# A change to a kernel

A Trainium2 kernel in Tile. Each change is traced through the code before it is run; then its result is given, and at the end why.

## The inputs

From the reference program:

~~~python
D_MODEL = 1024
BATCH = 1
SEQ = 1024
DEPTH = 1
FFN_HIDDEN = 2816
FFN_RESIDUAL_WEIGHT = 0.5
MLA_HEADS = 8
MLA_NOPE_DIM = 64
MLA_ROPE_DIM = 32
MLA_V_DIM = 64
Q_LORA_RANK = 192
KV_LORA_RANK = 128
ROPE_THETA = 10000.0
MAX_POS_OFFSET = 1024
FOX_HEADS = 8
FOX_HEAD_DIM = 64
FOX_WIDTH = FOX_HEADS * FOX_HEAD_DIM
FOX_BF_MIN = 1.0
FOX_BF_MAX = 6.0
MLA_WIDTH = MLA_HEADS * MLA_V_DIM
Q_BLOCK = 128
RMS_EPS = 1e-6
IN_SPLIT_SIZES = (Q_LORA_RANK, KV_LORA_RANK, MLA_ROPE_DIM,
                  FOX_WIDTH, FOX_WIDTH, FOX_WIDTH, FOX_HEADS,
                  D_MODEL, D_MODEL)
IN_WIDTH = sum(IN_SPLIT_SIZES)
kernel_name = "hybrid_mla_fox_macaron_gated"
_drawn_inputs = setup_inputs
def setup_inputs(seed: int = 0) -> dict:
    key = jax.random.key(seed)
    ks = iter(jax.random.split(key, 40))
    f32 = jnp.float32
    def w(shape, fan_in):
        return jax.random.normal(next(ks), (DEPTH,) + shape, f32) * (fan_in ** -0.5)
    def gain(*shape):
        return 1.0 + 0.02 * jax.random.normal(next(ks), (DEPTH,) + shape, f32)
    x = jax.random.normal(next(ks), (BATCH, SEQ, D_MODEL), f32)
    offsets = jax.random.randint(next(ks), (BATCH, 1), 0, MAX_POS_OFFSET, dtype=jnp.int32)
    positions = (offsets + jnp.arange(SEQ, dtype=jnp.int32)[None, :]).astype(jnp.int32)
    return {
        "x": x,
        "positions": positions,
        "ffn1_norm": gain(D_MODEL),
        "ffn1_w_gate": w((D_MODEL, FFN_HIDDEN), D_MODEL),
        "ffn1_w_up": w((D_MODEL, FFN_HIDDEN), D_MODEL),
        "ffn1_w_down": w((FFN_HIDDEN, D_MODEL), FFN_HIDDEN),
        "mix_norm": gain(D_MODEL),
        "w_in": w((D_MODEL, IN_WIDTH), D_MODEL),
        "mla_q_lat_norm": gain(Q_LORA_RANK),
        "mla_w_qb": w((Q_LORA_RANK, MLA_HEADS * (MLA_NOPE_DIM + MLA_ROPE_DIM)), Q_LORA_RANK),
        "mla_kv_lat_norm": gain(KV_LORA_RANK),
        "mla_w_kvb": w((KV_LORA_RANK, MLA_HEADS * (MLA_NOPE_DIM + MLA_V_DIM)), KV_LORA_RANK),
        "mla_q_nope_gain": gain(MLA_NOPE_DIM),
        "mla_q_rope_gain": gain(MLA_ROPE_DIM),
        "mla_k_nope_gain": gain(MLA_NOPE_DIM),
        "mla_k_rope_gain": gain(MLA_ROPE_DIM),
        "fox_q_gain": gain(FOX_HEAD_DIM),
        "fox_k_gain": gain(FOX_HEAD_DIM),
        "fox_b_f": jax.random.uniform(next(ks), (DEPTH, FOX_HEADS), f32, FOX_BF_MIN, FOX_BF_MAX),
        "w_branch_mla": w((MLA_WIDTH, D_MODEL), MLA_WIDTH),
        "w_branch_fox": w((FOX_WIDTH, D_MODEL), FOX_WIDTH),
        "b_gate": 0.02 * jax.random.normal(next(ks), (DEPTH, 2, D_MODEL), f32),
        "w_o": w((D_MODEL, D_MODEL), D_MODEL),
        "ffn2_norm": gain(D_MODEL),
        "ffn2_w_gate": w((D_MODEL, FFN_HIDDEN), D_MODEL),
        "ffn2_w_up": w((D_MODEL, FFN_HIDDEN), D_MODEL),
        "ffn2_w_down": w((FFN_HIDDEN, D_MODEL), FFN_HIDDEN),
    }
def setup_inputs(seed=0):
    import zlib
    import numpy as np
    out = dict(_drawn_inputs(seed))
    spreads = {}
    factors = {'ffn1_norm': 6.41,
     'mix_norm': 8.0,
     'mla_q_lat_norm': 8.0,
     'mla_kv_lat_norm': 8.0,
     'mla_q_nope_gain': 8.0,
     'mla_q_rope_gain': 8.0,
     'mla_k_nope_gain': 8.0,
     'mla_k_rope_gain': 8.0,
     'fox_q_gain': 8.0,
     'fox_k_gain': 8.0,
     'b_gate': 35.22,
     'ffn2_norm': 7.414}
    for name, (base, spread) in spreads.items():
        noise = np.random.default_rng([zlib.crc32(name.encode()), seed]).standard_normal(out[name].shape)
        drawn = base * np.exp(spread * noise) if base else spread * noise
        out[name] = __import__('jax').numpy.asarray(drawn.astype(out[name].dtype))
    for name, factor in factors.items():
        out[name] = (out[name] * factor).astype(out[name].dtype)
    return out
~~~

## The kernel

This version passes the check below. Parts that the changes do not touch are left out, as marked.

~~~python
from contextlib import contextmanager
import numpy as np
import concourse.bass as bass
import concourse.tile as tile
from concourse import mybir
from concourse.masks import make_causal_mask, make_identity, make_upper_triangular
F32 = mybir.dt.float32
F32R = mybir.dt.float32r
BF16 = mybir.dt.bfloat16
I32 = mybir.dt.int32
AF = mybir.ActivationFunctionType
ALU = mybir.AluOpType
AX = mybir.AxisListType
P = 128
T = 1024
NT = T // P
D = 1024
KD = D // P
HID = 2816
NH = HID // P
HEADS = 8
HD = 64
RD = 32
RH = RD // 2
QLAT = 192
KVLAT = 128
LATW = QLAT + KVLAT + RD + HEADS
QHD = HD + RD
EPS = 1e-6
MASK = -3.0e38
HALF = 512
C_FQ = QLAT + KVLAT + RD
C_FK = C_FQ + HEADS * HD
C_FV = C_FK + HEADS * HD
C_FL = C_FV + HEADS * HD
C_GM = C_FL + HEADS
C_GF = C_GM + D
class Layer:
    def __init__(self, tc, ins, out):
        self.tc = tc
        self.nc = tc.nc
        self.i = ins
        self.out = out
        self.bcount = 0
    def psa(self, name="psa"):
        return self.ps.tile([P, 1024], F32, tag="a", bufs=2, name=name)
    def psb(self, name="psb"):
        return self.ps.tile([P, 512], F32, tag="b", bufs=3, name=name)
    def psg(self, name="psg"):
        return self.ps.tile([P, 512], F32, tag="g", bufs=1, name=name)
    def psbg(self):
        self.bcount = (self.bcount + 1) % 4
        return self.psg() if self.bcount == 3 else self.psb()
    def slot(self, tag, dt=F32):
        bufs = {"u": 4, "v": 2, "act": 2, "wd": 2}[tag]
        return self.big.tile([P, 4096], dt, tag=tag, bufs=bufs, name="s_" + tag)
    def rsqrt(self, ss, inv_n):
        nc = self.nc
        n = ss.shape[1]
        a = self.sm.tile([P, 24], F32, tag="rs_a", bufs=2, name="rs_a")[:, :n]
        y = self.sm.tile([P, 24], F32, tag="rs_y", bufs=2, name="rs_y")[:, :n]
        t = self.sm.tile([P, 24], F32, tag="rs_t", bufs=2, name="rs_t")[:, :n]
# ... lines 63 to 69 left out
    def rsqrt1(self, ss, inv_n):
        nc = self.nc
        a, y, t, r = (self.sm.tile([P, 1], F32, tag="r1" + c, bufs=3, name="r1" + c) for c in "aytr")
        v = nc.vector
        v.tensor_scalar(out=a, in0=ss, scalar1=-0.5 * inv_n, scalar2=-0.5 * EPS, op0=ALU.mult, op1=ALU.add)
        nc.scalar.activation(y, ss, AF.Abs_reciprocal_sqrt, bias=self.eps, scale=inv_n)
        v.tensor_scalar(out=t, in0=y, scalar1=y, scalar2=a, op0=ALU.mult, op1=ALU.mult)
        v.tensor_scalar(out=r, in0=t, scalar1=1.5, scalar2=y, op0=ALU.add, op1=ALU.mult)
        return r
    @contextmanager
    def in_order(self, *engines):
# ... lines 81 to 86 left out
        for i in traced[start:]:
# ... lines 88 to 90 left out
            if e in prev:
                self.tc.add_manual_dep(
# ... lines 93 to 97 left out
    def follow(self, name):
        self.tc.add_manual_dep(
            self.nc.cur_bb.bb.instructions[-1], name,
            mybir.DependencyInfo(mybir.DependencyClass.NoSync, mybir.DependencyReason.DATA),
            reason="follow",
        )
    def mm3(self, out, lh, ll, rh, rl, start, stop):
        mm = self.nc.tensor.matmul
        mm(out, lhsT=lh, rhs=rh, start=start, stop=False)
        mm(out, lhsT=lh, rhs=rl, start=False, stop=False)
        mm(out, lhsT=ll, rhs=rh, start=False, stop=stop)
    def split_sb(self, hi, lo, src):
        self.nc.scalar.copy(hi, src)
        self.nc.vector.tensor_tensor(out=lo, in0=src, in1=hi, op=ALU.subtract)
    def run(self):
        tc = self.tc
        with tc.tile_pool(name="cst", bufs=1) as self.cst, \
                tc.tile_pool(name="sm", bufs=2) as self.sm, \
                tc.tile_pool(name="big", bufs=1) as self.big, \
                tc.tile_pool(name="ring", bufs=1) as self.ring, \
                tc.tile_pool(name="dram", bufs=1, space=bass.MemoryType.DRAM) as self.dram, \
                tc.tile_pool(name="ps", bufs=1, space=bass.MemoryType.PSUM) as self.ps:
            self.layer()
    def layer(self):
# ... lines 122 to 125 left out
        gc = self.ring.tile([KD, P], F32, tag="y", bufs=2, name="gc")
# ... lines 127 to 135 left out
        def tail(t):
            if t < 0:
                mix["g"] = self.gain("mix_norm")
                lat["w"] = self.in_weights("lat", None)
                return
            self.norm_tile(mix, t)
            if t >= 2:
                self.lat_tile(lat["w"], mix, t - 2)
# ... lines 144 to 155 left out
        ws.append(self.wo_weights(1, "v"))
        norm2 = self.norm_begin(x, self.gain("ffn2_norm"), ("act", "wd"), junk_y=True)
        first = [self.col_split(l) for l in self.ffn_loads("ffn2", 0)]
        for n in range(2):
# ... lines 160 to 166 left out
        def tail2(t):
            if t >= 0:
                cut = (0, HALF, D) if t == NT - 1 else (0, D)
                for e, f in zip(cut, cut[1:]):
                    self.nc.sync.dma_start(self.out[0][t * P:(t + 1) * P, e:f], x[t // 4][:, t % 4, e:f])
        self.ffn(x, norm2, "ffn2", "v", "u", first, tail2)
    def start(self, norm, loads, gc):
        ET = mybir.EngineType
        nc = self.nc
        diag = self.ring.tile([P, NT, P], F32, tag="atp", bufs=2, name="diag")
        ready = lambda t: self.norm_parts(norm, t, diag[:, t, :] if "vvvvvvvv"[t] == "d" else None, "vvvvvvvv"[t])
        self.g1 = self.cst.tile([P, KD, 1], F32, name="g1")
        with self.in_order(ET.Activation, ET.DVE, ET.PE):
            warm = self.psg("warm")
            for k in range(20):
                nc.tensor.transpose(warm[:, (k % 4) * P:(k % 4 + 1) * P], self.ident, self.ident)
            (s0, t0, c0), (s1, t1, c1), (s2, t2, c2), (s3, t3, c3) = (ready(t) for t in range(4))
            def gain():
                pc = self.psb("pgain")
                nc.tensor.transpose(pc[:, :KD], gc, self.ident[:KD, :KD])
                nc.vector.tensor_copy(self.g1[:, :, 0], pc[:, :KD])
            box = []
            pg, pu = self.psbg(), self.psbg()
            pair = slice(0, 256)
            a, b = (lambda o=o, k=k: self.high(o, box[k], norm["hi"][0], pair) for k, o in enumerate((pg, pu)))
            def w():
                for k in range(4):
                    nc.tensor.transpose(warm[:, (k % 4) * P:(k % 4 + 1) * P], self.ident, self.ident)
            w0 = lambda: box.append(self.col_split(loads[0], gain=self.g1, eng=nc.gpsimd, low=None))
            w1 = lambda: box.append(self.col_split(loads[1], gain=self.g1, eng=nc.gpsimd, low=None))
            for f in (s0, gain, t0, s1, t1, s2, c0, t2, s3, c1, w0, a, w1, t3, b, c2, c3):
                f()
            return self.first_half(norm, box, [ready(t) for t in range(4, NT)], (pg, pu))
    def first_half(self, norm, first, parts, begun=None):
# ... lines 201 to 203 left out
        hi, lo = hT[0][0], hT[1][0]
        cols = slice(256 if begun else 0, HALF)
        a, b = (lambda o=o, w=w: self.high(o, w, hi, cols) for o, w in ((pg, first[0]), (pu, first[1])))
        (ca, cb), (da, db) = (self.low(o, w, hi, lo) for o, w in ((pg, first[0]), (pu, first[1])))
# ... lines 208 to 216 left out
        return first, (pg, pu)
    def high(self, o, w, hi, cols=slice(0, HALF)):
        for k in range(KD):
            self.nc.tensor.matmul(
                o[:, cols], lhsT=w[0][:, k, :], rhs=hi[:, k, cols], start=k == 0 and cols.start == 0, stop=False
            )
    def low(self, o, w, hi, lo):
        def first():
            for k in range(KD):
                self.nc.tensor.matmul(o, lhsT=w[1][:, k, :], rhs=hi[:, k, :], start=False, stop=False)
        def second():
            for k in range(KD):
                self.nc.tensor.matmul(o, lhsT=w[0][:, k, :], rhs=lo[:, k, :], start=False, stop=k == KD - 1)
        return first, second
    def constants(self):
        nc = self.nc
        c = self.cst
        self.ident = c.tile([P, P], F32, name="ident")
        make_identity(nc, self.ident)
        self.eps = c.tile([P, 1], F32, name="eps")
        nc.gpsimd.memset(self.eps, EPS)
        warm = self.sm.tile([P, 1], F32, tag="ss", bufs=4, name="warm")
        nc.scalar.activation(warm, self.eps, AF.Abs_reciprocal_sqrt)
        d = self.dram
        self.xd = d.tile([T, D], F32, name="xd")
        self.latd = d.tile([NT, P, LATW], F32, name="latd")
        self.ad = d.tile([HEADS, 4, T], F32, name="ad")
        self.bd = d.tile([HEADS, 4, T], F32, name="bd")
        self.gd = d.tile([2, KD, P, T], F32, name="gd")
        self.fd = d.tile([2, 2, 4, P, T], F32, name="fd")
        self.mn = d.tile([2, 2, HEADS, HD, T], F32, name="mn")
        self.mr = d.tile([2, HEADS, RD, T], F32, name="mr")
        self.mk = d.tile([2, RD, T], F32, name="mk")
        self.vd = d.tile([2, NT, P, HEADS * P], F32, name="vd")
        self.rd = d.tile([2, 4, 2, T], F32, name="rd")
        self.atd = d.tile([2, 4, P, T], F32, name="atd")
    def constants2(self):
        nc = self.nc
        c = self.cst
        i = self.i
        self.maskb = c.tile([P, P], BF16, name="maskb")
        make_causal_mask(nc, self.maskb, mask_val=MASK)
        cols = c.tile([P, 8], F32, name="cols")
        self.halfpi, self.gq, self.gk, self.gqm, self.gkm = (cols[:, k:k + 1] for k in range(5))
        nc.gpsimd.memset(cols, 1.0)
        nc.gpsimd.memset(self.halfpi, float(np.float32(np.pi / 2)))
        for j in range(2):
            nc.sync.dma_start(self.gq[j * HD:(j + 1) * HD, :], i["fox_q_gain"].rearrange("a d -> d a"))
            nc.sync.dma_start(self.gk[j * HD:(j + 1) * HD, :], i["fox_k_gain"].rearrange("a d -> d a"))
            nc.sync.dma_start(self.gqm[j * HD:(j + 1) * HD, :], i["mla_q_nope_gain"].rearrange("a d -> d a"))
            nc.sync.dma_start(self.gkm[j * HD:(j + 1) * HD, :], i["mla_k_nope_gain"].rearrange("a d -> d a"))
        nc.vector.tensor_scalar(out=self.gq, in0=self.gq, scalar1=HD ** -0.5, scalar2=None, op0=ALU.mult)
        nc.vector.tensor_scalar(out=self.gqm, in0=self.gqm, scalar1=QHD ** -0.5, scalar2=None, op0=ALU.mult)
        self.bg = c.tile([P, 2, KD], F32, name="bg")
        for s in range(2):
            nc.sync.dma_start(self.bg[:, s, :], i["b_gate"][0, s].rearrange("(k p) -> p k", p=P))
        nc.vector.tensor_scalar(out=self.bg, in0=self.bg, scalar1=0.5, scalar2=None, op0=ALU.mult)
        f = self.sm.tile([4, P], F32, tag="self", bufs=1, name="self")
        one = self.sm.tile([2, HD], F32, tag="selo", bufs=1, name="selo")
        nc.gpsimd.memset(f, 0.0)
        nc.gpsimd.memset(one, 0.5)
        nc.sync.dma_start(f[0:2, :HD], one)
        nc.sync.dma_start(f[2:4, HD:], one)
        self.sel = c.tile([4, P], F32R, name="sel")
        nc.vector.tensor_copy(self.sel, f)
    def load_x(self, x, src, tiles):
        for t in tiles:
            self.nc.sync.dma_start(x[t // 4][:, t % 4, :], src[t * P:(t + 1) * P, :])
    def gain(self, name):
        g = self.ring.tile([P, D], F32, tag="atp", bufs=2, name="gain")
        self.nc.sync.dma_start(g, self.i[name].partition_broadcast(P)[:, 0, :])
        return g
    def norm_begin(self, x, g, tags, junk_y=False, spill=None):
        return dict(x=x, g=g, tags=tags, junk_y=junk_y, spill=spill, hi=[], lo=[])
    def norm_tile(self, st, t):
        for part in self.norm_parts(st, t):
            part()
    def norm_parts(self, st, t, diag=None, how=None):
        nc = self.nc
        hi, lo = st["hi"], st["lo"]
        if t % 4 == 0:
            for l in (hi, lo):
                l.append(self.slot(st["tags"][t // 4], F32R).rearrange("p (k n) -> p k n", k=KD))
        s = slice((t % 4) * P, (t % 4 + 1) * P)
        xt = st["x"][t // 4][:, t % 4, :]
        h, l = hi[-1][:, :, s], lo[-1][:, :, s]
        box = {}
        def scale():
# ... lines 305 to 308 left out
            else:
                y = self.ring.tile([P, D], F32, tag="y", bufs=2, name="y")
            box["y"] = y
            ss = self.sm.tile([P, 1], F32, tag="ss", bufs=4, name="ss")
# ... lines 313 to 321 left out
            elif how:
                {"v": nc.vector, "p": nc.gpsimd}[how].tensor_scalar(out=y, in0=xt, scalar1=r, scalar2=None, op0=ALU.mult)
            else:
                nc.vector.scalar_tensor_tensor(out=y, in0=xt, scalar=r, in1=st["g"], op0=ALU.mult, op1=ALU.mult)
        def transpose():
            ps = box["ps"] = self.psa().rearrange("p (k n) -> p k n", k=KD)
            for k in range(KD):
                yk = box["y"][:, k * P:(k + 1) * P]
                if diag is not None:
                    nc.tensor.matmul(ps[:, k, :], lhsT=yk, rhs=diag, start=True, stop=True)
                else:
                    nc.tensor.transpose(ps[:, k, :], yk, self.ident)
        def split():
            nc.scalar.copy(h, box["ps"])
            nc.vector.tensor_tensor(out=l, in0=box["ps"], in1=h, op=ALU.subtract)
        return scale, transpose, split
    def col_load(self, pieces):
        nc = self.nc
        st = self.ring.tile([P, 8, P], F32, tag="stg", bufs=2, name="stg")
        k0 = 0
        for src in pieces:
            nk = src.shape[1]
            nc.sync.dma_start(st[:, k0:k0 + nk, :], src)
            k0 += nk
        return st, k0
    def col_split(self, loaded, low=None, gain=None, eng=None):
        st, k0 = loaded
        if gain is not None:
            (eng or self.nc.gpsimd).tensor_tensor(
                out=st, in0=st, in1=gain.broadcast_to([P, KD, P]), op=ALU.mult
            )
        hi = self.ring.tile([P, 8, P], F32R, tag="whi", bufs=2, name="whi")
        lo = self.ring.tile([P, 8, P], F32R, tag="wlo", bufs=2, name="wlo")
        nc = self.nc
        nc.scalar.copy(hi[:, :k0], st[:, :k0])
        (low or nc.vector).tensor_tensor(out=lo[:, :k0], in0=st[:, :k0], in1=hi[:, :k0], op=ALU.subtract)
        return hi, lo
    def col_block(self, pieces):
        return self.col_split(self.col_load(pieces))
    def col_tile(self, w):
        return self.col_block([w.rearrange("(k p) n -> p k n", p=P)])
    def proj_half(self, o, wb, hT, n, ks=range(KD)):
        (wh, wl), (hi, lo) = wb, hT
        for k in ks:
            self.mm3(o, wh[:, k, :], wl[:, k, :], hi[n][:, k, :], lo[n][:, k, :], k == 0, k == KD - 1)
    def proj_T(self, wb, hT):
        ps = self.psa()
        for n in range(2):
            self.proj_half(ps[:, n * HALF:(n + 1) * HALF], wb, hT, n)
        return ps
    def ffn_loads(self, name, j, which=("gate", "up")):
        return [
            self.col_load([self.i[f"{name}_w_{s}"][0][:, j * P:(j + 1) * P].rearrange("(k p) n -> p k n", p=P)])
            for s in which
        ]
    def ffn(self, x, norm, name, atag, wtag, first, tail, gain=None):
# ... lines 378 to 380 left out
        CH = 2
        pend = None
        for c in range(NH // CH + 1):
            cur = None
            if c < NH // CH:
                act = self.slot(atag, F32R).rearrange("p (j s n) -> p j s n", j=CH, s=2)
                wds = self.slot(wtag, F32R).rearrange("p (j s n) -> p j s n", j=CH, s=2)
                for jj in range(CH):
                    j = c * CH + jj
                    if j == 0:
                        for n in range(2):
                            s = slice(n * HALF, (n + 1) * HALF)
                            blocks, (pg, pu) = first
                            if n == 1:
# ... lines 395 to 401 left out
                            a = self.ring.tile([P, HALF], F32, tag="y", bufs=2, name="a0")
# ... lines 403 to 410 left out
                    a = self.ring.tile([P, T], F32, tag="y", bufs=2, name="a")
# ... lines 412 to 415 left out
                for jj in range(CH):
                    j = c * CH + jj
                    st = self.ring.tile([P, D], F32, tag="stg", bufs=2, name="stgd")
# ... lines 419 to 443 left out
    def rope_tables(self, cos, sin, tmp):
        nc = self.nc
        v = nc.vector
        sm = self.sm
        inv = (10000.0 ** (-np.arange(RH) / RH)).astype(np.float32)
        fr = sm.tile([P, RH], F32, tag="fr", bufs=1, name="fr")
        for i in range(RH):
            nc.gpsimd.memset(fr[:, i:i + 1], float(inv[i]))
        pi = sm.tile([P, NT], I32, tag="pi", bufs=1, name="pi")
        nc.sync.dma_start(pi, self.i["positions"][0].rearrange("(t p) -> p t", p=P))
        pf = sm.tile([P, NT], F32, tag="pf", bufs=1, name="pf")
# ... lines 455 to 478 left out
    def rotate(self, dst, src, tabs, t):
        v = self.nc.vector
        nh = src.shape[1]
        tmp = self.sm.tile([P, HEADS, RH], F32, tag="rot", bufs=1, name="rot")[:, :nh, :]
# ... lines 483 to 488 left out
        v.tensor_tensor(out=d1, in0=x1, in1=c1, op=ALU.mult)
        v.tensor_tensor(out=d1, in0=d1, in1=tmp, op=ALU.subtract)
        v.tensor_tensor(out=tmp, in0=x1, in1=s1, op=ALU.mult)
        v.tensor_tensor(out=d2, in0=x2, in1=c2, op=ALU.mult)
        v.tensor_tensor(out=d2, in0=d2, in1=tmp, op=ALU.add)
    def in_weights(self, name, c0):
        nc = self.nc
# ... lines 496 to 499 left out
        for kk in range(KD // 2):
            ks = slice(2 * kk, 2 * kk + 2)
            st = self.ring.tile([P, 2, n], F32, tag="stg", bufs=2, name="stgi")
            if name == "lat":
                nc.sync.dma_start(st[:, :, :C_FQ], w_in[:, ks, :C_FQ])
                nc.sync.dma_start(st[:, :, C_FQ:], w_in[:, ks, C_FL:C_FL + HEADS])
            else:
                nc.sync.dma_start(st, w_in[:, ks, c0:c0 + n])
            nc.scalar.copy(wh[:, ks, :], st)
            nc.gpsimd.tensor_tensor(out=wl[:, ks, :], in0=st, in1=wh[:, ks, :], op=ALU.subtract)
        return wh, wl
    def in_tile(self, ps, w, hT, t, ks=range(KD)):
        (wh, wl), (hh, hl) = w, hT
        s = slice((t % 4) * P, (t % 4 + 1) * P)
        for k in ks:
            self.mm3(
                ps, hh[t // 4][:, k, s], hl[t // 4][:, k, s], wh[:, k, :], wl[:, k, :], k == 0, k == KD - 1,
            )
    def lat_tile(self, w, norm, t):
        ps = self.psbg()[:, :LATW]
        self.in_tile(ps, w, (norm["hi"], norm["lo"]), t)
        la = self.ring.tile([P, LATW], F32, tag="y", bufs=2, name="lat")
        self.nc.scalar.copy(la, ps)
        self.nc.sync.dma_start(self.latd[t], la)
    def in_proj(self, hT, gates):
        nc = self.nc
        groups = (("q", C_FQ), ("k", C_FK), ("v", C_FV))
        due = {}
        def stages(gen, at):
            for h in at:
                due.setdefault(h, []).append(lambda g=gen: next(g, None))
        for m in range(NT):
# ... lines 532 to 535 left out
        for h in range(2 * 3 * NT):
            gi, t, half = h // (2 * NT), h // 2 % NT, h % 2
            name, c0 = groups[gi]
            if t == 0 and half == 0:
                w = self.in_weights(name, c0)
                if gi == 0:
                    self.mla_weights()
            if half == 0:
                ps = self.psb("psin")
            self.in_tile(ps, w, hT, t, range(4 * half, 4 * half + 4))
            if half == 1:
                if name == "v":
                    vt = self.ring.tile([P, HEADS, P], F32R, tag="y", bufs=2, name="vtf")
# ... lines 549 to 561 left out
    def split_v(self, dst, src):
        nc = self.nc
        flat = dst.rearrange("p h c -> p (h c)").rearrange("p (g c) -> p g c", c=2 * P)
        s4 = src.rearrange("p (g j) d -> p g j d", j=2)
        for j in range(2):
            h = flat[:, :, j * 192:j * 192 + HD]
            l = flat[:, :, HD + j * HD:2 * HD + j * HD]
            nc.scalar.copy(h, s4[:, :, j, :])
            nc.vector.tensor_tensor(out=l, in0=s4[:, :, j, :], in1=h, op=ALU.subtract)
    def fox_qk(self, t, ps, name):
        nc = self.nc
        which, g = (0, self.gq) if name == "q" else (1, self.gk)
        yy = self.ring.tile([P, 2, HEADS, HD], F32, tag="y", bufs=2, name="qk")
# ... lines 575 to 577 left out
        ss = self.sm.tile([P, HEADS], F32, tag="ss8", bufs=2, name="ss8")
        nc.vector.tensor_reduce(out=ss, in_=sq, op=ALU.add, axis=AX.X)
        r = self.rsqrt(ss, 1.0 / HD)
        nc.vector.tensor_tensor(out=y, in0=src, in1=r.unsqueeze(2).broadcast_to([P, HEADS, HD]), op=ALU.mult)
# ... lines 582 to 584 left out
        for p in range(4):
            nc.tensor.transpose(pt[:, p * P:(p + 1) * P], yf[:, p * P:(p + 1) * P], self.ident)
        sp = self.ring.tile([P, 2, HALF], F32R, tag="atp", bufs=2, name="qks")
        nc.scalar.activation(sp[:, 0, :], pt, AF.Copy, scale=g)
# ... lines 589 to 596 left out
    def forget(self):
        nc = self.nc
        v = nc.vector
        N = NT * HEADS
        w = self.ring.tile([P, 8, N], F32, tag="stg", bufs=2, name="fg")
# ... lines 602 to 604 left out
        fb = self.sm.tile([P, HEADS], F32, tag="fb", bufs=1, name="fb")
        nc.sync.dma_start(fb, self.i["fox_b_f"].partition_broadcast(P)[:, 0, :])
        v.tensor_tensor(out=z3, in0=z3, in1=fb.unsqueeze(1).broadcast_to([P, NT, HEADS]), op=ALU.add)
        v.scalar_tensor_tensor(out=az, in0=z, scalar=-1.0, in1=z, op0=ALU.mult, op1=ALU.max)
        nc.scalar.activation(e, az, AF.Exp, scale=-1.0)
        v.tensor_scalar(out=u, in0=e, scalar1=1.0, scalar2=None, op0=ALU.add)
        nc.scalar.activation(l, u, AF.Ln)
        v.tensor_scalar(out=u, in0=u, scalar1=-1.0, scalar2=None, op0=ALU.add)
        v.tensor_scalar(out=m, in0=u, scalar1=0.0, scalar2=None, op0=ALU.is_equal)
        v.tensor_tensor(out=u, in0=u, in1=m, op=ALU.add)
        v.reciprocal(u, u)
        v.tensor_tensor(out=l, in0=l, in1=e, op=ALU.mult)
        v.tensor_tensor(out=l, in0=l, in1=u, op=ALU.mult)
        v.tensor_tensor(out=m, in0=m, in1=e, op=ALU.mult)
        v.tensor_tensor(out=l, in0=l, in1=m, op=ALU.add)
        lf, pre = w[:, 6, :], w[:, 7, :]
        v.scalar_tensor_tensor(out=lf, in0=z, scalar=0.0, in1=l, op0=ALU.min, op1=ALU.subtract)
        nc.gpsimd.memset(pre[:, :HEADS], 0.0)
        for t in range(1, NT):
            a, b = slice((t - 1) * HEADS, t * HEADS), slice(t * HEADS, (t + 1) * HEADS)
            nc.gpsimd.tensor_tensor(out=pre[:, b], in0=pre[:, a], in1=lf[:, a], op=ALU.add)
        to = self.ring.tile([P, 2, P], F32, tag="stg", bufs=2, name="tri")
        make_upper_triangular(nc, to[:, 0, :], 1.0, diag=True)
        nc.gpsimd.memset(to[:, 1, :], 1.0)
        yield
        ps = self.psb()
        nc.tensor.matmul(ps[:, :N], lhsT=to[:, 0, :], rhs=lf, start=True, stop=False)
        nc.tensor.matmul(ps[:, :N], lhsT=to[:, 1, :], rhs=pre, start=False, stop=True)
        c = self.sm.tile([P, N], F32, tag="cc", bufs=1, name="cc")
        v.tensor_copy(c, ps[:, :N])
        yield
        pa = self.psa()
        for t in range(NT):
            nc.tensor.transpose(
                pa[:HEADS, t * P:(t + 1) * P], c[:, t * HEADS:(t + 1) * HEADS], self.ident
            )
        pc = pa[:HEADS, :]
        ones = self.ring.tile([HEADS, T], F32, tag="stg", bufs=2, name="ones")
        nc.gpsimd.memset(ones, 1.0)
        for r in (1, 3):
            nc.sync.dma_start(self.ad[:, r, :], ones)
            nc.sync.dma_start(self.bd[:, r - 1, :], ones)
        for sgn, dst, r0 in ((1.0, self.ad, 0), (-1.0, self.bd, 1)):
            hi = self.ring.tile([HEADS, T], F32R, tag="stg", bufs=2, name="chi")
            nc.scalar.activation(hi, pc, AF.Copy, scale=sgn)
            nc.sync.dma_start(dst[:, r0, :], hi.bitcast(F32))
            lo = self.ring.tile([HEADS, T], F32R, tag="stg", bufs=2, name="clo")
            v.scalar_tensor_tensor(out=lo, in0=pc, scalar=sgn, in1=hi, op0=ALU.mult, op1=ALU.subtract)
            nc.sync.dma_start(dst[:, r0 + 2, :], lo.bitcast(F32))
    def mla_weights(self):
# ... lines 655 to 657 left out
        gb = self.slot("v")
        at = 0
        for name, n in (
            ("glat", QLAT + KVLAT), ("m_tab", 8 * P), ("m_la", LATW), ("m_qn", HEADS * QHD),
            ("m_kn", HEADS * QHD), ("m_qr", HEADS * RD), ("m_gr", 2 * RD), ("m_sq", HEADS * HD),
        ):
            setattr(self, name, gb[:, at:at + n])
            at += n
        for dst, src in (
            (self.glat[:, :QLAT], "mla_q_lat_norm"), (self.glat[:, QLAT:], "mla_kv_lat_norm"),
            (self.m_gr[:, :RD], "mla_q_rope_gain"), (self.m_gr[:, RD:], "mla_k_rope_gain"),
        ):
            nc.sync.dma_start(dst, i[src].partition_broadcast(P)[:, 0, :])
        cos, sin, tmp = (self.m_qn[:, k * P:(k + 1) * P] for k in range(3))
        self.rope_tables(cos, sin, tmp)
        self.tabs = []
        for s in range(2):
            tabs = [self.m_tab[:, (4 * s + k) * P:(4 * s + k + 1) * P] for k in range(4)]
            for tab, base, half in zip(tabs, (cos, sin, cos, sin), (0, 1, 1, 0)):
                g = self.m_gr[:, s * RD + half * RH:s * RD + half * RH + RH]
                v.tensor_tensor(
                    out=tab.rearrange("p (t f) -> p t f", t=NT), in0=base.rearrange("p (t f) -> p t f", t=NT),
                    in1=g.unsqueeze(1).broadcast_to([P, NT, RH]), op=ALU.mult,
                )
            self.tabs.append(tabs)
        wr = self.slot("v", F32R)
        QW = HEADS * QHD
# ... lines 685 to 688 left out
        w2 = self.ring.tile([P, 2, HALF], F32R, tag="whi", bufs=2, name="wkv2")
# ... lines 690 to 695 left out
        ):
            st = self.ring.tile([P, 1024], F32, tag="stg", bufs=2, name="stgm")[:src.shape[0], :src.shape[1]]
            nc.sync.dma_start(st, src)
            self.split_sb(hi, lo, st)
    def mla_proj(self, t):
# ... lines 701 to 704 left out
        W = QLAT + KVLAT
        kr = la[:, W:W + RD]
        ss = self.sm.tile([P, 4], F32, tag="ss4", bufs=2, name="ss4")
# ... lines 708 to 718 left out
        krr = self.sm.tile([P, 1, RD], F32, tag="krr", bufs=2, name="krr")
        self.rotate(krr, kr.unsqueeze(1), self.tabs[1], t)
        yield
        pt = self.psb()[:, :3 * P]
        for k, a in enumerate((0, P, QLAT)):
            nc.tensor.transpose(pt[:, k * P:(k + 1) * P], la[:, a:a + P], self.ident)
        lt = self.ring.tile([P, 2, 3 * P], F32R, tag="wlo", bufs=2, name="lt")
        nc.scalar.copy(lt[:, 0, :], pt)
        v.tensor_tensor(out=lt[:, 1, :], in0=pt, in1=lt[:, 0, :], op=ALU.subtract)
        q0, q1, kv = (
            [lt[:rows, s, k * P:(k + 1) * P] for s in range(2)] for k, rows in enumerate((P, QLAT - P, P))
        )
        yield
        QW = HEADS * QHD
        s24 = self.sm.tile([P, 3, HEADS], F32, tag="s24", bufs=2, name="s24")
        pq, pk = self.psa("psmq"), self.psa("psmk")
        for g in range(2):
            s = slice(g * QW // 2, (g + 1) * QW // 2)
            o = pq[:, g * HALF:g * HALF + QW // 2]
            self.mm3(o, q0[0], q0[1], self.wq[0][0][:, s], self.wq[0][1][:, s], True, False)
            self.mm3(o, q1[0], q1[1], self.wq[1][0][:, s], self.wq[1][1][:, s], False, True)
        for g in range(2):
            o = pk[:, g * HALF:(g + 1) * HALF]
            self.mm3(o, kv[0], kv[1], self.wkv[g][0], self.wkv[g][1], True, True)
        heads4 = lambda a: a.rearrange("p (g h d) -> p g h d", g=2, h=4)
        qp = pq.rearrange("p (g n) -> p g n", g=2)[:, :, :QW // 2].rearrange("p g (h d) -> p g h d", h=4)
        kp = pk.rearrange("p (h d) -> p h d", h=HEADS)
        W = HEADS * HD
# ... lines 747 to 750 left out
        sq = self.m_qn.rearrange("p (h d) -> p h d", h=HEADS)
        v.tensor_reduce(out=s24[:, 0, :], in_=sq[:, :, :HD], op=ALU.add, axis=AX.X)
        v.tensor_reduce(out=s24[:, 1, :], in_=sq[:, :, HD:], op=ALU.add, axis=AX.X)
        v.tensor_scalar(
            out=s24[:, 1, :], in0=s24[:, 1, :], scalar1=float(HD // RD), scalar2=None, op0=ALU.mult
        )
        sk = self.m_sq.rearrange("p (h d) -> p h d", h=HEADS)
        nc.scalar.activation(sk, kp[:, :, :HD], AF.Square)
        v.tensor_reduce(out=s24[:, 2, :], in_=sk, op=ALU.add, axis=AX.X)
        vt = self.ring.tile([P, HEADS, P], F32R, tag="wlo", bufs=2, name="vt")
        self.split_v(vt, kp[:, :, HD:])
# ... lines 762 to 772 left out
        self.rotate(qrr, self.m_qr.rearrange("p (h d) -> p h d", h=HEADS), self.tabs[0], t)
        tok = slice(t * P, (t + 1) * P)
        for which, nat, g, sc in (
            (0, self.m_qn, self.gqm, QHD ** -0.5), (1, self.m_kn[:, :W], self.gkm, 1.0)
        ):
# ... lines 778 to 784 left out
            hi = self.ring.tile([P, T], F32R, tag="whi", bufs=2, name="mhi")
            lo = self.ring.tile([P, T], F32R, tag="wlo", bufs=2, name="mlo")
# ... lines 787 to 807 left out
    def gate_steps(self, hT):
# ... lines 809 to 813 left out
        def prep(i):
            if i >= len(order):
                return
            s, d, n = order[i]
            if i > 0 and order[i - 1][:2] == (s, d):
                weights[i] = weights[i - 1]
            else:
                c0 = (C_GM, C_GF)[s] + d * P
                load = self.col_load([w_in[:, c0:c0 + P].rearrange("(k p) n -> p k n", p=P)])
                weights[i] = self.col_split(load, nc.gpsimd if i else nc.vector)
        def step(i, q):
            s, d, n = order[i]
            if q == 0:
                self.gps = self.psb("psgate") if i % 2 and i < 2 else self.psg("psgate")
                prep(i + 1)
            self.proj_half(self.gps, weights[i], hT, n, range(4 * q, 4 * q + 4))
            if q == 1:
                z = self.ring.tile([P, HALF], F32, tag="y", bufs=2, name="z")
                nc.scalar.activation(z, self.gps, AF.Tanh, bias=self.bg[:, s, d:d + 1], scale=0.5)
                nc.sync.dma_start(self.gd[s, d][:, n * HALF:(n + 1) * HALF], z)
        prep(0)
        return [lambda a=(i, q): step(*a) for i in range(len(order)) for q in range(2)]
    def branch_mla_steps(self):
        nc = self.nc
        box, state = {}, {}
        def piece(p):
            if p == 0:
                box["at"] = self.at_slots("u")
            self.split_at(box["at"], 0, p)
        def gates():
            self.mf = [self.slot("u").rearrange("p (k n) -> p k n", k=4) for _ in range(2)]
            for k in range(2):
                nc.sync.dma_start(self.mf[k], self.gd[0, 4 * k:4 * k + 4].rearrange("d p n -> p d n"))
        def prep(d):
            if d < KD:
                state[d] = self.branch_blocks(self.i["w_branch_mla"][0], d)
        def step(d, n, last=False):
            if n == 0 and d % 2 == 0:
                prep(d + 2)
            ps = self.branch_half(box["at"], state[d - d % 2], d, n, self.psbg() if last else self.psg())
            z = self.mf[d // 4][:, d % 4, n * HALF:(n + 1) * HALF]
            nc.vector.scalar_tensor_tensor(out=z, in0=z, scalar=1.0, in1=ps, op0=ALU.add, op1=ALU.mult)
        pieces = [lambda p=p: piece(p) for p in range(4)]
        return pieces, lambda: prep(0), gates, [lambda last=False, a=(d, n): step(*a, last) for d in range(KD) for n in range(2)]
    def attention(self, gates):
        nc = self.nc
# ... lines 860 to 864 left out
        GR = NT // 2
        def load(k):
            if k >= 2 * HEADS:
                return
            a, h = divmod(k, HEADS)
            if h % 2 == 0:
                vb = vbuf[:, (k // 2) % 2]
                nc.sync.dma_start(
                    vb.bitcast(F32), self.vd[a][:, :, h * P:(h + 2) * P].rearrange("t p c -> p t c")
                )
            ops[k] = self.mla_ops(h) if a == 0 else self.fox_ops(h)
# ... lines 876 to 882 left out
        for i in range(2 * HEADS * GR):
# ... lines 884 to 886 left out
            if g == 0:
                load(k + 1)
                if j == 0:
                    atp = self.ring.tile([P, T], F32, tag="atp", bufs=2, name="atp")
                    rs = self.sm.tile([P, NT, 2], F32, tag="rsum", bufs=2, name="rsum")
# ... lines 892 to 900 left out
            if i <= 55:
                while gates and done < total * (i + 1) / 55:
                    gates.pop(0)()
                    done += 1
                if len(gates) <= 8 and pieces:
                    pieces.pop(0)()
            else:
# ... lines 908 to 912 left out
                for _ in range(2 if i % 2 else 1):
                    if len(mla) > 5:
                        mla.pop(0)()
            if self.rest is not None and (i - 1) % GR == 1:
                self.rest()
                self.rest = None
            if late is not None:
                late[1]()
            late = self.later(a, h, g, j, pr, vbuf[:, (k // 2) % 2, :, j * P:(j + 1) * P], atp, rs)
        for f in late[0]:
            f()
        first = self.branch_blocks(self.i["w_branch_fox"][0], 0)
        late[1]()
        for f in mla:
            f(True)
        return first
    def mla_ops(self, h):
        ops = self.slot("wd", F32R).rearrange("p (s n) -> p s n", s=4)
        for which in range(2):
            for s in range(2):
                o = ops[:QHD, 2 * which + s, :].bitcast(F32)
                self.nc.sync.dma_start(o[:HD], self.mn[which, s, h])
                self.nc.sync.dma_start(o[HD:], self.mk[s] if which else self.mr[s, h])
        qh, ql, kh, kl = (ops[:QHD, s, :] for s in range(4))
        return [(qh, kh), (qh, kl), (ql, kh)]
    def fox_ops(self, h):
        nc = self.nc
        r = slice((h % 2) * HD, (h % 2 + 1) * HD)
        ops = self.slot("wd", F32R).rearrange("p (s n) -> p s n", s=4)
        a1, b1, a2, b2 = (ops[:, s, :] for s in range(4))
# ... lines 943 to 950 left out
    def scores(self, passes, i, j, rs, pbuf):
        nc = self.nc
        mm = nc.tensor.matmul
        n = (i + 1) * P
        q = slice(i * P, (i + 1) * P)
        at = P if n == HALF + P else 0
        ps = self.psa("pss")[:, at:]
        cuts = [0, max(n, 2 * P)] if n <= HALF else [0, HALF - at, n]
        for b, e in zip(cuts, cuts[1:]):
            last = e >= n
            for k, (a, bb) in enumerate(passes):
                mm(ps[:, b:e], lhsT=a[:, q], rhs=bb[:, b:e], start=k == 0, stop=k == len(passes) - 1)
            if last:
                nc.vector.tensor_tensor(out=ps[:, n - P:n], in0=ps[:, n - P:n], in1=self.maskb, op=ALU.add)
        nm = self.sm.tile([P, 1], F32, tag="nm", bufs=4, name="nm")
        nc.vector.tensor_reduce(out=nm, in_=ps[:, :n], op=ALU.max, axis=AX.X, negate=True)
        pn = pbuf[:, self.pcount % 4, :]
        self.pcount += 1
        nc.scalar.activation(pn[:, :n], ps[:, :n], AF.Exp, bias=nm, accum_out=rs[:, i, j:j + 1])
        return pn
    def later(self, a, h, g, j, pr, v, atp, rs):
        nc = self.nc
        mm = nc.tensor.matmul
        rows, other = slice(j * HD, (j + 1) * HD), slice((1 - j) * HD, (2 - j) * HD)
        slab = self.slot("v", F32R).rearrange("p (s c n) -> p s c n", s=2, c=4)
        def transposes(c):
            if c == 0:
                for s in range(2):
                    nc.gpsimd.memset(slab[:, s, g, :P].bitcast(F32), 0.0)
            pt = self.psb("pspt")
            for e, kt in enumerate((2 * c + 1, 2 * c)):
                for m in range(2):
                    if kt > 2 * g + m:
                        continue
                    o = e * 256 + m * P
                    nc.tensor.transpose(pt[:, o:o + P], pr[m][:, kt * P:(kt + 1) * P], self.ident)
            s0 = P if c == g else 0
            hi = slab[:, 0, c, s0:]
            nc.scalar.copy(hi, pt[:, s0:])
            nc.vector.tensor_tensor(out=slab[:, 1, c, s0:], in0=pt[:, s0:], in1=hi, op=ALU.subtract)
        def product():
            po = self.psb("pspv")[:, :256]
            for kt in range(2 * g + 2):
                c, e = kt // 2, 1 - kt % 2
                for s in range(2):
                    mm(
                        po, lhsT=v[:, kt, :], rhs=slab[:, s, c, e * 256:(e + 1) * 256],
                        start=kt == 0 and s == 0, stop=kt == 2 * g + 1 and s == 1,
                    )
            cs = slice(g * 256, (g + 1) * 256)
            tmp = self.sm.tile([P, 256], F32, tag="cmb", bufs=2, name="cmb")
            nc.scalar.copy(tmp[rows], po[other])
            nc.vector.tensor_tensor(out=atp[rows, cs], in0=po[rows], in1=tmp[rows], op=ALU.add)
            if g == NT // 2 - 1 and j == 1:
                self.finish_pair(a, h // 2, atp, rs)
        return [lambda c=c: transposes(c) for c in range(g + 1)], product
    def finish_pair(self, a, p, atp, rs):
        if (a, p) == (1, 3):
            return self.finish_last(atp, rs)
        nc = self.nc
        ri = self.sm.tile([P, 2, NT], F32, tag="rinv", bufs=1, name="rinv")
        nc.vector.reciprocal(ri.rearrange("p j t -> p t j"), rs)
        pr = self.psb()[:2 * NT, :P]
        nc.tensor.transpose(pr, ri.rearrange("p j t -> p (j t)"), self.ident)
        rt = self.ring.tile([2 * NT, P], F32, tag="y", bufs=2, name="rt")
        nc.scalar.mul(rt, pr, 0.5)
        nc.sync.dma_start(self.rd[a, p].rearrange("j (t q) -> (j t) q", t=NT), rt)
        def rest():
            rb = self.ring.tile([P, T], F32, tag="y", bufs=2, name="rb")
            for j in range(2):
                nc.sync.dma_start(rb[j * HD:(j + 1) * HD, :], self.rd[a, p, j:j + 1, :].partition_broadcast(HD)[:, 0, :])
            nc.gpsimd.tensor_tensor(out=atp, in0=atp, in1=rb, op=ALU.mult)
            nc.sync.dma_start(self.atd[a, p], atp)
        self.rest = rest
    def finish_last(self, atp, rs):
        nc = self.nc
        ri = self.sm.tile([P, NT, 2], F32, tag="rinv", bufs=1, name="rinv")
        nc.vector.reciprocal(ri, rs)
        rh = self.sm.tile([P, NT, 2, 2], F32R, tag="rhl", bufs=1, name="rhl")
        nc.vector.tensor_copy(rh[:, :, :, 0], ri)
        nc.vector.tensor_tensor(out=rh[:, :, :, 1], in0=ri, in1=rh[:, :, :, 0], op=ALU.subtract)
        rf = rh.bitcast(F32).rearrange("p t j s -> p t (j s)")
        for n in range(2):
            s = slice(n * HALF, (n + 1) * HALF)
            pr = self.psb()[:4, :]
            for m in range(4):
                nc.tensor.transpose(pr[:, m * P:(m + 1) * P], rf[:, 4 * n + m, :], self.ident)
            r2 = self.ring.tile([4, HALF], F32R, tag="y", bufs=2, name="r2")
            nc.scalar.copy(r2, pr)
            pb = self.psb()
            nc.tensor.matmul(pb, lhsT=self.sel, rhs=r2, start=True, stop=True)
            nc.vector.tensor_tensor(out=atp[:, s], in0=atp[:, s], in1=pb, op=ALU.mult)
        self.at_last = atp
    def at_slots(self, tag):
        return [self.slot(tag, F32R).rearrange("p (g n) -> p g n", g=4) for _ in range(2)]
    def split_at(self, at, a, p):
        if (a, p) == (1, 3):
            st = self.at_last
        else:
            st = self.ring.tile([P, T], F32, tag="stg", bufs=2, name="sta")
            self.nc.sync.dma_start(st, self.atd[a, p])
        self.split_sb(at[0][:, p, :], at[1][:, p, :], st)
    def branch_blocks(self, w, d):
        return self.col_block([w[:, e * P:(e + 1) * P].rearrange("(k p) n -> p k n", p=P) for e in (d, d + 1)])
    def branch_half(self, at, wb, d, n, ps):
        (ah, al), (wh, wl) = at, wb
        t = slice(n * HALF, (n + 1) * HALF)
        for k in range(4):
            kk = (d % 2) * 4 + k
            self.mm3(ps, wh[:, kk, :], wl[:, kk, :], ah[:, k, t], al[:, k, t], k == 0, k == 3)
        return ps
    def gate(self, s, d):
        z = self.ring.tile([P, T], F32, tag="y", bufs=2, name="sg")
        self.nc.sync.dma_start(z, self.gd[s, d])
        return z
    def branch_fox(self, first, hook):
        nc = self.nc
        at = self.at_slots("v")
        for p in range(4):
            self.split_at(at, 1, p)
        blocks = {0: first}
        prep = lambda d: blocks.update({d: self.branch_blocks(self.i["w_branch_fox"][0], d)}) if d < KD else None
# ... lines 1073 to 1075 left out
        for d in range(KD):
# ... lines 1077 to 1082 left out
            for n in range(2):
                t = slice(n * HALF, (n + 1) * HALF)
                ps = self.branch_half(at, w, d, n, self.psbg())
                nc.vector.scalar_tensor_tensor(out=g[:, t], in0=g[:, t], scalar=1.0, in1=ps, op0=ALU.add, op1=ALU.mult)
                nc.vector.tensor_tensor(out=g[:, t], in0=g[:, t], in1=self.mf[d // 4][:, d % 4, t], op=ALU.add)
                self.split_sb(hi[n][:, d, :], lo[n][:, d, :], g[:, t])
        return hi, lo
    def wo_weights(self, n, tag):
        wo = self.i["w_o"][0].rearrange("(k p) n -> p k n", p=P)
        wh = self.slot(tag, F32R).rearrange("p (k n) -> p k n", k=KD)
        wl = self.slot(tag, F32R).rearrange("p (k n) -> p k n", k=KD)
        for kk in range(KD // 2):
            ks = slice(2 * kk, 2 * kk + 2)
            st = self.ring.tile([P, 2, HALF], F32, tag="stg", bufs=2, name="stgo")
            self.nc.sync.dma_start(st, wo[:, ks, n * HALF:(n + 1) * HALF])
            self.split_sb(wh[:, ks, :], wl[:, ks, :], st)
        return wh, wl
    def w_o(self, x, mixed, ws, t, n):
        mh, ml = mixed
        s = slice((t % 4) * P, (t % 4 + 1) * P)
        c = slice(n * HALF, (n + 1) * HALF)
        po = self.psbg()
        for k in range(KD):
            self.mm3(
                po, mh[t // 4][:, k, s], ml[t // 4][:, k, s], ws[n][0][:, k, :], ws[n][1][:, k, :],
                k == 0, k == KD - 1,
            )
        xt = x[t // 4][:, t % 4, c]
        self.nc.vector.tensor_tensor(out=xt, in0=po, in1=xt, op=ALU.add)
_INS = [
    "x", "positions", "ffn1_norm", "ffn1_w_gate", "ffn1_w_up", "ffn1_w_down", "mix_norm", "w_in",
# ... lines 1114 to 1117 left out
def kernel(**inputs):
    import concourse.bacc as _bacc
    from concourse.bass_utils import run_bass_kernel_spmd as _run
    nc = _bacc.Bacc("TRN2", target_bir_lowering=False, num_devices=1)
    arrays, args = {}, {}
    for name in _INS:
        a = np.ascontiguousarray(inputs[name])
        arrays[f"in_{name}_dram"] = a
        args[name] = nc.dram_tensor(
            f"in_{name}_dram", a.shape, mybir.dt.from_np(a.dtype), kind="ExternalInput"
        ).ap()
    out = nc.dram_tensor("out_0_dram", (1, T, D), F32, kind="ExternalOutput").ap()
# ... lines 1130 to 1134 left out
~~~

## The check

Each version is built for the chip and then run in the instruction-level simulator with its race detector on. The run must end, and the outputs must be finite and agree with the reference within bounds. A version can fail by a data race, a semaphore race, a deadlock, NaN or inf, wrong values, a read of memory that it has not written, or a refusal by the build. The simulator fills memory that was never written with NaN and refuses most reads of bytes that still belong to an earlier tile. Tile gives a tile its slot at its first write; tiles of one tag take their slots in the order in which the code first writes them, while other ready work may be reordered; a deadlock over slots is found when the kernel is built. The race detector takes semaphore waits and drains, with what follows from them, as order. Queue order serves between TensorE's matmuls and transposes, except in the row-tile case below; on another engine it does not order a compute instruction's write after an earlier compute instruction's read, whatever the distance. It also counts as data races, when nothing orders them, two engines on one PSUM bank and 32-partition quadrant, reads included; two matmuls from different row tiles of one tiling mode into one bank and quadrant; and two Pool instructions in which different Q7 cores both read or both write the same 16 partitions, the cores being counted from each operand's start partition. A wait on an engine's compute instruction covers its earlier compute instructions. Most reads of SBUF or PSUM bytes last written under another tensor's name are refused, padding included.

## Change 1, to the kernel above

~~~diff
--- before.py
+++ after.py
@@ -271,14 +271,6 @@
         for s in range(2):
             nc.sync.dma_start(self.bg[:, s, :], i["b_gate"][0, s].rearrange("(k p) -> p k", p=P))
         nc.vector.tensor_scalar(out=self.bg, in0=self.bg, scalar1=0.5, scalar2=None, op0=ALU.mult)
-        f = self.sm.tile([4, P], F32, tag="self", bufs=1, name="self")
-        one = self.sm.tile([2, HD], F32, tag="selo", bufs=1, name="selo")
-        nc.gpsimd.memset(f, 0.0)
-        nc.gpsimd.memset(one, 0.5)
-        nc.sync.dma_start(f[0:2, :HD], one)
-        nc.sync.dma_start(f[2:4, HD:], one)
-        self.sel = c.tile([4, P], F32R, name="sel")
-        nc.vector.tensor_copy(self.sel, f)
     def load_x(self, x, src, tiles):
         for t in tiles:
             self.nc.sync.dma_start(x[t // 4][:, t % 4, :], src[t * P:(t + 1) * P, :])
@@ -974,9 +966,6 @@
         rows, other = slice(j * HD, (j + 1) * HD), slice((1 - j) * HD, (2 - j) * HD)
         slab = self.slot("v", F32R).rearrange("p (s c n) -> p s c n", s=2, c=4)
         def transposes(c):
-            if c == 0:
-                for s in range(2):
-                    nc.gpsimd.memset(slab[:, s, g, :P].bitcast(F32), 0.0)
             pt = self.psb("pspt")
             for e, kt in enumerate((2 * c + 1, 2 * c)):
                 for m in range(2):
@@ -989,18 +978,22 @@
             nc.scalar.copy(hi, pt[:, s0:])
             nc.vector.tensor_tensor(out=slab[:, 1, c, s0:], in0=pt[:, s0:], in1=hi, op=ALU.subtract)
         def product():
-            po = self.psb("pspv")[:, :256]
-            for kt in range(2 * g + 2):
+            po = self.psb("pspv")
+            for kt in range(2 * g + 1):
                 c, e = kt // 2, 1 - kt % 2
                 for s in range(2):
                     mm(
-                        po, lhsT=v[:, kt, :], rhs=slab[:, s, c, e * 256:(e + 1) * 256],
-                        start=kt == 0 and s == 0, stop=kt == 2 * g + 1 and s == 1,
+                        po[:, :256], lhsT=v[:, kt, :], rhs=slab[:, s, c, e * 256:(e + 1) * 256],
+                        start=kt == 0 and s == 0, stop=False,
                     )
-            cs = slice(g * 256, (g + 1) * 256)
-            tmp = self.sm.tile([P, 256], F32, tag="cmb", bufs=2, name="cmb")
-            nc.scalar.copy(tmp[rows], po[other])
-            nc.vector.tensor_tensor(out=atp[rows, cs], in0=po[rows], in1=tmp[rows], op=ALU.add)
+            mm(po[:, 256:], lhsT=v[:, 2 * g + 1, :], rhs=slab[:, :, g, P:2 * P], start=False, stop=True)
+            tmp = self.sm.tile([P, 4 * P], F32, tag="cmb", bufs=2, name="cmb")[rows]
+            nc.scalar.copy(tmp, po[other])
+            nc.vector.tensor_tensor(out=tmp, in0=po[rows], in1=tmp, op=ALU.add)
+            at = atp[rows, g * 256:(g + 1) * 256]
+            nc.gpsimd.tensor_copy(at[:, :P], tmp[:, :P])
+            nc.gpsimd.tensor_tensor(out=tmp[:, P:2 * P], in0=tmp[:, P:2 * P], in1=tmp[:, 2 * P:3 * P], op=ALU.add)
+            nc.gpsimd.tensor_tensor(out=at[:, P:], in0=tmp[:, P:2 * P], in1=tmp[:, 3 * P:], op=ALU.add)
             if g == NT // 2 - 1 and j == 1:
                 self.finish_pair(a, h // 2, atp, rs)
         return [lambda c=c: transposes(c) for c in range(g + 1)], product
@@ -1024,9 +1017,18 @@
         self.rest = rest
     def finish_last(self, atp, rs):
         nc = self.nc
+        f = self.ring.tile([4, P], F32, tag="y", bufs=2, name="self")
+        one = self.ring.tile([2, HD], F32, tag="y", bufs=2, name="selo")
+        nc.gpsimd.memset(f, 0.0)
+        nc.gpsimd.memset(one, 0.5)
+        nc.sync.dma_start(f[0:2, :HD], one)
+        nc.sync.dma_start(f[2:4, HD:], one)
+        sel = self.ring.tile([4, P], F32R, tag="atp", bufs=2, name="sel")
+        nc.vector.tensor_copy(sel, f)
         ri = self.sm.tile([P, NT, 2], F32, tag="rinv", bufs=1, name="rinv")
         nc.vector.reciprocal(ri, rs)
-        rh = self.sm.tile([P, NT, 2, 2], F32R, tag="rhl", bufs=1, name="rhl")
+        rh = self.sm.tile([P, HEADS, RH], F32R, tag="rot", bufs=1, name="rhl")
+        rh = rh[:, :NT, :4].rearrange("p t (j s) -> p t j s", j=2)
         nc.vector.tensor_copy(rh[:, :, :, 0], ri)
         nc.vector.tensor_tensor(out=rh[:, :, :, 1], in0=ri, in1=rh[:, :, :, 0], op=ALU.subtract)
         rf = rh.bitcast(F32).rearrange("p t j s -> p t (j s)")
@@ -1038,7 +1040,7 @@
             r2 = self.ring.tile([4, HALF], F32R, tag="y", bufs=2, name="r2")
             nc.scalar.copy(r2, pr)
             pb = self.psb()
-            nc.tensor.matmul(pb, lhsT=self.sel, rhs=r2, start=True, stop=True)
+            nc.tensor.matmul(pb, lhsT=sel, rhs=r2, start=True, stop=True)
             nc.vector.tensor_tensor(out=atp[:, s], in0=atp[:, s], in1=pb, op=ALU.mult)
         self.at_last = atp
     def at_slots(self, tag):
~~~

### Trace

1. The diff, hunk by hunk.
   - `constants2` loses `f`, `one` and `self.sel` (tags "self", "selo", and a constant).
   - `transposes` loses the Pool memset of `slab[:, s, g, :P]`.
   - `product` uses the whole bank `po` [128, 512]. The loop stops at kt = 2g, and one matmul for kt = 2g+1 writes columns 256:512. Tag "cmb" grows from 256 to 512 floats. The combination gains one `nc.gpsimd.tensor_copy` and two `nc.gpsimd.tensor_tensor` on `rows`.
   - `finish_last` builds `f` and `one` in ring tag "y" and `sel` in ring tag "atp". `rh` moves to tag "rot".
   - The matmul there reads `sel`.

2. Does anything still read the removed zeros? For c < g, s0 = 0, and both kt = 2c+1 and 2c fill all 512 columns. For c = g, `s0 = P`, so columns 128:512 are written: kt = 2g+1 with m = 1 at 128:256, and kt = 2g at 256:512.
   - g = 0: the loop has kt = 0 only, c = 0, e = 1, reading 256:512.
   - g = 2: kt = 0..3 read full chunks 0 and 1, and kt = 4 reads chunk 2, columns 256:512.
   - g = 3: kt = 6 reads chunk 3, columns 256:512.
   - The extra matmul reads `slab[:, :, g, P:2 * P]`, which is 128:256.

   Columns 0:128 of chunk g are never read, so the removal leaves no unwritten read.

3. Does the second region accumulate correctly? The first matmul has start=True and clears the bits of the bank in the four quadrants. It sets bits for columns 0:256 only. The matmul on `po[:, 256:]` has start=False, finds clear bits and overwrites. The Trainium skill's PSUM page gives this rule for disjoint columns of one bank. No matmul with stop=True covers 0:256, but that page measures `last_mm` as having no effect.

   The moving operand is [128, 2, 128], 256 elements, against a 256-column output. The element count agrees; whether the builder wants equal dimension lists is not printed.

4. Is the arithmetic the same? Columns 0:128 (m = 0) need kt 0..2g, which `po[:, :128]` holds. Columns 128:256 (m = 1) also need kt = 2g+1: its hi part is in 256:384 and its lo part in 384:512. Adding `po[rows]` to the copy of `po[other]` joins the two halves of v. The Pool lines then form tmp[128:256] + tmp[256:384] + tmp[384:512]. The values agree.

5. Operand rules: the Act copy shifts 64 partitions, as the old `tmp[rows], po[other]` did. The Vector add takes one PSUM and one SBUF input. Pool touches only `at` and `tmp`, both SBUF. All 512 columns of `po` are written before the read.

6. Space: cmb adds 2 × 1024 = 2048 bytes. The removals return 512 + 256 + 512 + 128 = 1408, a net 640 bytes. The total cannot be formed with tiles left out.

7. Can `finish_last` deadlock? `f` and `one` take both "y" slots. `r2` is first written later, after `one` is free of its DMAs and `f` of the copy into `sel`. For "atp", the last pair's `atp` holds one slot. The other belonged to pair (1, 2), whose `rest` is called during the following head. `sel` ends at its second matmul. No cycle appears in the printed lines; part of `branch_fox` is left out.

8. `rh` in "rot": [128, 8, 16] in F32R is 512 bytes, the size of the old rot tile. The [:, :8, :4] view is fully written by the copy and the subtract, and the transposes read four adjacent floats per t. No padding is read.

9. What of the new Pool instructions' neighbours? For j = 1, `rows = slice(64, 128)`, so `at` and `tmp` start at partition 64. Counted from the operand's start, core 0 takes 64..79 and core 3 takes 112..127. For a 128-partition Pool instruction, core 4 takes 64..79. For j = 0 the cores agree with the full mapping.

   The question is which full-width Pool instruction may be in flight beside a j = 1 product. `prep` calls `self.col_split(load, nc.gpsimd if i else nc.vector)`, whose `lo[:, :k0]` subtract runs on Pool over all 128 partitions. `attention` pops these gate steps while i <= 55, between one `late[1]()` and the next.

10. Does a wait separate them? The subtract reads `st` (DMA) and `hi` (Act), and writes a "wlo" slot whose earlier readers are PE matmuls. None of these is Pool's product.

    Act can carry order indirectly: tag "cmb" has two slots, so the copy of product p+2 waits for Pool's work of product p. A later Act `hi` copy then covers product p, but not p+1 or p+2.

    A middle trip: a j = 1 head's product at g = 1 ends with `nc.gpsimd.tensor_tensor(out=at[:, P:], ...)`. A gate step of the next iterations queues the weight subtract. Its `hi` copy on Act follows that product's `tmp` copy, which precedes the Pool adds. Nothing reads those adds until `rest`, so no wait on them stands in front of the subtract.

11. Does queue order suffice? The Trainium skill's GPSIMD page says that consecutive Pool instructions are not a barrier between cores: a core starts the next as soon as its own share is done. Core 4 can therefore read partitions 64..79 of `st` while core 0 still reads 64..79 of `tmp`, and the same holds for the writes to `lo` and `at`. The check counts this pairing as a data race. Tile orders by access to tiles, and these share none. Before the change, the printed Pool operands start at partition 0, so their core mappings agree.

12. `rest` multiplies all of `atp` on Pool after the j = 1 writes. It shares `atp`, so Tile has a dependency to wait on and that pair closes. In `finish_last`, the memsets of `f` and `one` touch partitions 0..3 on core 0, which conflicts with no other core.

13. Weighing: arithmetic, PSUM bits, written bytes and slots close. The 3-D moving operand and the 640 bytes are minor doubts. The open fault is the unordered pair of Pool instructions with shifted core mapping, met during the first heads with j = 1. It would fail to matter only if Tile put a Pool self-wait there that the printed lines do not call for. The forecast is a data race.

Verdict before the run: it fails with a data race (chance of passing: 36 in 100).

### Result

The version passed the check.

## Why change 1 passed

A near version deadlocked:

~~~text
DeadlockException: Deadlock detected!
Tile whi_11735 (needed by I-11737, InstTensorCopy from kernel.py::348) is waiting for a slot of tag 'whi' (without tag= or offset=, a tile's tag is its name) of pool 'ring' (bufs=2); all of that tag's slots are held by whi_11379, whi_11545.
Tile selo_11762 (needed by I-11764, InstMemset from kernel.py::1023) is waiting for a slot of tag 'stg' of pool 'ring' (bufs=2); all of that tag's slots are held by self_11761, stg_11732.
If the tiles on a line above must be live at the same time, raise bufs= for their tag or give some of them another tag.
  line 1131, in kernel: with tile.TileContext(nc) as tc:
~~~

From that version to this one:

~~~diff
--- before.py
+++ after.py
@@ -623,5 +623,5 @@
         nc.tensor.matmul(ps[:, :N], lhsT=to[:, 0, :], rhs=lf, start=True, stop=False)
         nc.tensor.matmul(ps[:, :N], lhsT=to[:, 1, :], rhs=pre, start=False, stop=True)
-        c = z
+        c = self.sm.tile([P, N], F32, tag="cc", bufs=1, name="cc")
         v.tensor_copy(c, ps[:, :N])
         yield
@@ -1018,6 +1018,6 @@
     def finish_last(self, atp, rs):
         nc = self.nc
-        f = self.ring.tile([4, P], F32, tag="stg", bufs=2, name="self")
-        one = self.ring.tile([2, HD], F32, tag="stg", bufs=2, name="selo")
+        f = self.ring.tile([4, P], F32, tag="y", bufs=2, name="self")
+        one = self.ring.tile([2, HD], F32, tag="y", bufs=2, name="selo")
         nc.gpsimd.memset(f, 0.0)
         nc.gpsimd.memset(one, 0.5)
@@ -1028,5 +1028,6 @@
         ri = self.sm.tile([P, NT, 2], F32, tag="rinv", bufs=1, name="rinv")
         nc.vector.reciprocal(ri, rs)
-        rh = self.sm.tile([P, NT, 2, 2], F32R, tag="rhl", bufs=1, name="rhl")
+        rh = self.sm.tile([P, HEADS, RH], F32R, tag="rot", bufs=1, name="rhl")
+        rh = rh[:, :NT, :4].rearrange("p t (j s) -> p t j s", j=2)
         nc.vector.tensor_copy(rh[:, :, :, 0], ri)
         nc.vector.tensor_tensor(out=rh[:, :, :, 1], in0=ri, in1=rh[:, :, :, 0], op=ALU.subtract)
~~~

The place that could most easily have broken is `finish_last`, which now makes `f`, `one` and `sel` in the middle of the end of `attention`. There, `first = self.branch_blocks(...)` stands before `late[1]()`. Its `col_load` fills a "stg" tile, which `col_split` can release only after its copy gets a "whi" slot.

In the near version both `f` and `one` used "stg". The message shows that copy waiting for "whi", held by `whi_11379` and `whi_11545`, while `selo_11762` waits for "stg", held by `self_11761` and `stg_11732`. `sel` needs `one`, and the `pb` matmul needs `sel`. Likely the "whi" holders are released by the remaining `mla` steps, `for f in mla: f(True)`, whose "b" PSUM tiles come after those of `finish_last` in tag order; the message does not name that link.

The passing version puts both tiles in tag "y". They take its two slots, the DMAs free `one`, the copy into `sel` frees `f`, and `r2` follows them in tag order. The weight load no longer stands in their way. The rule is first-write order within a tag, from the check; the two waits are from the message.

The other new parts hold: the final matmul finds clear bits in `po[:, 256:]`, as the Trainium skill's PSUM page states, and no removed zero is read.

On a chip. No chip run of this version is shown, and a pass in the simulator leaves that open.

The trace in hindsight. Steps 9 to 11 carried the wrong forecast. Step 11 says "Tile orders by access to tiles, and these share none", and turns the lack of a printed wait into a race. That Tile adds no order for shifted Pool operands was assumed, not shown. The hazard itself is real: core 0 serves 64..79 in a j = 1 product and core 4 in a full-width subtract. The run reported no race, but what ordered the pair is not shown. The check counts such a pair, when unordered, as a data race, so the pass means that its detector found none unordered.

Step 7 reached the right verdict on slots but looked only at "y" and "atp" inside `finish_last`. It did not visit `first = self.branch_blocks(...)` just before `late[1]()`, which shows why "y" is safe where "stg" is not.

Step 3's doubt about the three-dimensional moving operand is answered by the build: it was accepted. The byte counts in steps 6 and 8 are right.

To carry over. When small tiles move into a shared ring tag, check which tile of that tag already holds a slot at the call site, and what later code must run to free it. Two Pool operands with different start partitions are a hazard to examine, but a missing printed wait alone does not show that Tile leaves them unordered.
